# A change to a kernel

A Trainium2 kernel in Tile for eight cores. Each change is traced through the code before it is run; then its result is given, and at the end why.

## The inputs

From the reference program:

~~~python
D_MODEL = 1024
BATCH = 1
SEQ = 4096
DEPTH = 1
POOL_WIDTH = D_MODEL
POOL_WINDOWS = (2, 4, 8, 16)
N_POOL_GROUPS = len(POOL_WINDOWS)
POOL_GROUP_DIM = POOL_WIDTH // N_POOL_GROUPS
MLSTM_WIDTH = D_MODEL
N_HEADS = 4
HEAD_DIM = MLSTM_WIDTH // N_HEADS
QKV_BLOCK = 4
N_QKV_BLOCKS = MLSTM_WIDTH // QKV_BLOCK
CONV_K = 4
CHUNK = 128
MIX_WIDTH = POOL_WIDTH + MLSTM_WIDTH
IN_WIDTH = 2 * POOL_WIDTH + 3 * MLSTM_WIDTH
EPS = 1e-6
kernel_name = "hybrid_pool_mlstm_parallel_heads"
_first_inputs = setup_float32
_narrow_inputs = setup_float32
~~~

The reference program's inputs, by name, type and shape, before any split over the cores:

~~~text
x: bfloat16 [1, 4096, 1024]
norm_w: bfloat16 [1, 1024]
w_in: bfloat16 [1, 1024, 5120]
pool_w: bfloat16 [1, 4, 256, 256]
pool_scale: bfloat16 [1, 1024]
conv_w: bfloat16 [1, 4, 1024]
conv_b: bfloat16 [1, 1024]
w_q: bfloat16 [1, 256, 4, 4]
w_k: bfloat16 [1, 256, 4, 4]
w_v: bfloat16 [1, 256, 4, 4]
w_if: bfloat16 [1, 3072, 8]
b_if: bfloat16 [1, 8]
mh_norm_w: bfloat16 [1, 1024]
m_skip: bfloat16 [1, 1024]
w_out: bfloat16 [1, 2048, 1024]
final_norm_w: bfloat16 [1024]
~~~

## The kernel

This version passes the check below.

~~~python
import math
from contextlib import ExitStack
import concourse.bass as bass
import concourse.tile as tile
from concourse import mybir
from concourse.libnrt import PhysicalAddress, get_dma_mask_from_physical, logical_to_physical_core_id
ACT = mybir.ActivationFunctionType
ALU = mybir.AluOpType
BF = mybir.dt.bfloat16
F32 = mybir.dt.float32
ET = mybir.EngineType
D = 1024
ROWS = 512
HALO = 16
NT = 4
NH = 4
KT = 8
WINS = (2, 4, 8, 16)
EPS = 1e-6
GROUPS = [list(range(8))]
LN16 = math.log(16.0)
PK = 262
SIG, SIL, LNE = "sigmoid_and_others", "silu_and_others", "natural_log_exp_and_others"
def input_shard_spec():
    return {"x": (None, ("core_a", "core_b", "hbm"), None)}
def kernel(tc: tile.TileContext, ins: dict, outs: list) -> None:
    nc = tc.nc
    with ExitStack() as es:
        es.enter_context(
            tc.manual_schedule(engines={ET.PE, ET.Activation, ET.DVE, ET.Pool, ET.SP})
        )
        body(tc, nc, ins, outs, es)
def body(tc, nc, ins, outs, es):
    out = outs[0]
    x = ins["x"][0]
    w_in = ins["w_in"][0].rearrange("(k p) n -> p k n", p=128)
    w_out = ins["w_out"][0].rearrange("(k p) n -> p k n", p=128)
    V, S, T, G = nc.vector, nc.scalar, nc.tensor, nc.gpsimd
    cst = es.enter_context(tc.tile_pool(name="cst", bufs=1))
    per = es.enter_context(tc.tile_pool(name="per", bufs=1))
    rot = es.enter_context(tc.tile_pool(name="rot", bufs=2))
    pps = es.enter_context(tc.tile_pool(name="pps", bufs=8, space=bass.MemoryType.PSUM))
    def ps(shape, dt=F32):
        return pps.tile(shape, dt, tag="ps", name="ps")
    S.preload_act_table_set(SIG)
    xs_t = []
    def wblk(src):
        t = rot.tile([128, KT, 512], BF, tag="w", bufs=5, name="wb")
        h = KT // 2
        nc.sync.dma_start(out=t[:, 0:h, :], in_=src[:, 0:h, :])
        nc.sync.dma_start(out=t[:, h:KT, :], in_=src[:, h:KT, :])
        return t
    wb = {}
    def win(nm, i):
        c = {"px": 0, "pz": 1, "mx": 2, "mz": 3, "mo": 4}[nm] * D + i * 512
        wb[nm, i] = wblk(w_in[:, :, c : c + 512])
    def ldx(t):
        xt = per.tile([128, D], BF, name=f"x{t}")
        nc.sync.dma_start(out=xt[:], in_=x[t * 128 : (t + 1) * 128, :])
        xs_t.append(xt)
    nwT = cst.tile([128, KT], BF, name="nwT")
    vecs = cst.tile([64, 128], BF, name="vecs")
    ldx(0)
    ldx(1)
    w_mo0 = rot.tile([128, KT, 512], BF, tag="w", bufs=5, name="wb")
    wb["mo", 0] = w_mo0
    nc.sync.dma_start(out=w_mo0[:, 0:4, :], in_=w_in[:, 0:4, 4 * D : 4 * D + 512])
    with nc.allow_non_contiguous_dma(reason="small"):
        nc.sync.dma_start(out=nwT[:], in_=ins["norm_w"][0].rearrange("(k p) -> p k", p=128))
    ldx(2)
    nc.sync.dma_start(out=w_mo0[:, 4:8, :], in_=w_in[:, 4:8, 4 * D : 4 * D + 512])
    ldx(3)
    for row, nm in ((0, "conv_w"), (32, "conv_b"), (40, "pool_scale"), (48, "mh_norm_w"), (56, "m_skip")):
        if nm == "conv_w":
            nc.sync.dma_start(out=vecs[0:32, :], in_=ins[nm][0].rearrange("j (k p) -> (j k) p", p=128))
        else:
            nc.sync.dma_start(out=vecs[row : row + 8, :], in_=ins[nm][0].rearrange("(k p) -> k p", p=128))
    wsm = {}
    for nm in ("w_q", "w_k", "w_v"):
        t = cst.tile([128, KT, 4], BF, name=nm + "_s")
        nc.sync.dma_start(out=t[:], in_=ins[nm][0].rearrange("(k n) c d -> (n c) k d", n=32))
        wsm[nm] = t
    win("mo", 1)
    wif = cst.tile([128, 24, 8], BF, name="wif")
    nc.sync.dma_start(out=wif[:], in_=ins["w_if"][0].rearrange("(k p) g -> p k g", p=128))
    bi = cst.tile([36, 1], BF, name="bi")
    bsrc = ins["b_if"][0].rearrange("(g h) -> g h", h=4)
    nc.sync.dma_start(out=bi[0:4, :], in_=bsrc[0].unsqueeze(1))
    nc.sync.dma_start(out=bi[32:36, :], in_=bsrc[1].unsqueeze(1))
    win("mx", 0)
    win("mx", 1)
    win("pz", 0)
    pw = cst.tile([128, 4, 2, 256], BF, tag="pw", name="pw")
    nc.sync.dma_start(out=pw[:], in_=ins["pool_w"][0].rearrange("g (k p) d -> p g k d", p=128))
    zw = rot.tile([128, 512], BF, tag="xs", bufs=3, name="zw")
    V.memset(zw[:], 0.0)
    for _ in range(3):
        zp = ps([128, 512])
        for j in range(4):
            T.matmul(zp[:], lhsT=zw[:, 0:128], rhs=zw[:], start=(j == 0), stop=(j == 3))
    msk = cst.tile([128, 8], F32, name="msk")
    V.memset(msk[:], 1.0)
    V.memset(msk[:, 0:1], 0.0)
    pidv = V.partition_id()
    hm = cst.tile([128, 1], F32, name="hm")
    V.tensor_copy(out=hm[:], in_=msk[:, bass.ds(pidv, 1)])
    ihm = cst.tile([128, 1], F32, name="ihm")
    V.tensor_scalar(out=ihm[:], in0=hm[:], scalar1=-1.0, scalar2=1.0, op0=ALU.mult, op1=ALU.add)
    epsb = cst.tile([128, 1], F32, name="epsb")
    V.memset(epsb[:], EPS)
    ones4 = cst.tile([4, 128], F32, name="ones4")
    V.memset(ones4[:], 1.0)
    ident = cst.tile([128, 128], BF, name="ident")
    G.memset(ident[:], 0.0)
    eul = cst.tile([128, 1], F32, name="eul")
    G.memset(eul[:], math.e)
    mhalf = cst.tile([128, 1], F32, name="mhalf")
    G.memset(mhalf[:], -0.5)
    G.affine_select(
        out=ident[:], in_=ident[:], compare_op=ALU.not_equal, fill=1.0, base=0,
        pattern=[[-1, 128]], channel_multiplier=1,
    )
    ss = cst.tile([128, 5], F32, name="ss")
    rs = cst.tile([128, 5], F32, name="rs")
    bmask = cst.tile([128, 32], BF, name="bmask")
    def rms_stats(xt, n, c):
        jk = rot.tile([128, D], BF, tag="xs", bufs=3, name="jk")
        S.activation(out=jk[:n, :], in_=xt[:n, :], func=ACT.Square, accum_out=ss[:n, c : c + 1])
        G.tensor_scalar(
            out=rs[:n, c : c + 1], in0=ss[:n, c : c + 1], scalar1=1.0 / D, scalar2=EPS,
            op0=ALU.mult, op1=ALU.add,
        )
        G.tensor_tensor(out=rs[:n, c : c + 1], in0=rs[:n, c : c + 1], in1=mhalf[:n, :], op=ALU.pow)
    def rms_apply(xt, n, c):
        xn = rot.tile([128, D], BF, tag="xs", bufs=3, name="xn")
        V.tensor_scalar_mul(out=xn[:n, :], in0=xt[:n, :], scalar1=rs[:n, c : c + 1])
        return xn
    uT = per.tile([128, KT, HALO + ROWS], BF, tag="uT", name="uT")
    sg = per.tile([128, NT, D], BF, name="sg")
    def urow(t, k):
        return uT[:, k, HALO + t * 128 : HALO + (t + 1) * 128]
    def mo_proj(t, i):
        p = ps([128, 512])
        for k in range(KT):
            T.matmul(p[:], lhsT=urow(t, k), rhs=wb["mo", i][:, k, :], start=(k == 0), stop=(k == KT - 1))
        return p
    def mo_act(p, t, i):
        S.activation(out=sg[:, t, i * 512 : (i + 1) * 512], in_=p[:], func=ACT.Sigmoid)
    def trans_mm(xn, n):
        p = ps([128, KT, n], BF)
        for k in range(KT):
            T.transpose(p[:, k, :], xn[:n, k * 128 : (k + 1) * 128], ident[:n, :n])
        return p
    def trans_ev(p, n, c0):
        for h in range(2):
            V.tensor_mul(
                uT[:, h * 4 : h * 4 + 4, c0 : c0 + n], p[:, h * 4 : h * 4 + 4, :],
                nwT[:, h * 4 : h * 4 + 4].unsqueeze(2).to_broadcast([128, 4, n]),
            )
    rms_stats(xs_t[0], 128, 0)
    rms_stats(xs_t[1], 128, 1)
    xn = rms_apply(xs_t[0], 128, 0)
    tp0 = trans_mm(xn, 128)
    xn = rms_apply(xs_t[1], 128, 1)
    trans_ev(tp0, 128, HALO)
    tp1 = trans_mm(xn, 128)
    trans_ev(tp1, 128, HALO + 128)
    rms_stats(xs_t[2], 128, 2)
    p0 = mo_proj(0, 0)
    xn = rms_apply(xs_t[2], 128, 2)
    tp2 = trans_mm(xn, 128)
    trans_ev(tp2, 128, HALO + 256)
    rms_stats(xs_t[3], 128, 3)
    mo_act(p0, 0, 0)
    p1 = mo_proj(1, 0)
    xn = rms_apply(xs_t[3], 128, 3)
    tp3 = trans_mm(xn, 128)
    mo_act(p1, 1, 0)
    trans_ev(tp3, 128, HALO + 384)
    p2 = mo_proj(2, 0)
    mo_act(p2, 2, 0)
    p3 = mo_proj(3, 0)
    mo_act(p3, 3, 0)
    G.memset(bmask[:], 1.0)
    G.affine_select(
        out=bmask[:], in_=bmask[:], compare_op=ALU.is_ge, fill=0.0, base=0,
        pattern=[[-4, 32]], channel_multiplier=1,
    )
    G.affine_select(
        out=bmask[:], in_=bmask[:], compare_op=ALU.is_ge, fill=0.0, base=3,
        pattern=[[4, 32]], channel_multiplier=-1,
    )
    bd = {}
    for nm in ("w_q", "w_k", "w_v"):
        t = cst.tile([128, KT, 32, 4], BF, tag=nm + "_bd", name=nm + "_bd")
        G.tensor_tensor(
            out=t[:],
            in0=wsm[nm][:].unsqueeze(2).to_broadcast([128, KT, 32, 4]),
            in1=bmask[:].unsqueeze(1).unsqueeze(3).to_broadcast([128, KT, 32, 4]),
            op=ALU.mult,
        )
        bd[nm] = t[:].rearrange("p k n d -> p k (n d)")
    vT = cst.tile([128, 64], F32, name="vT")
    p = ps([128, 64], BF)
    T.transpose(p[:], vecs[:], ident[:64, :64])
    V.tensor_copy(out=vT[:], in_=p[:])
    convw = lambda j, k: vT[:, j * 8 + k : j * 8 + k + 1]
    convb = lambda k: vT[:, 32 + k : 33 + k]
    pscale = lambda k: vT[:, 40 + k : 41 + k]
    mhw = lambda k: vT[:, 48 + k : 49 + k]
    skipw = lambda k: vT[:, 56 + k : 57 + k]
    gx = cst.tile([128, KT, 36], BF, name="gx")
    gm = cst.tile([128, KT, 36], BF, name="gm")
    G.memset(gx[:], 0.0)
    G.memset(gm[:], 0.0)
    bdT = {}
    def fold_T(nm):
        p = ps([128, KT, 128], BF)
        for k in range(KT):
            T.transpose(p[:, k, :], bd[nm][:, k, :], ident[:])
        t = rot.tile([128, KT, 128], BF, tag="xs", bufs=3, name="bdT")
        S.copy(out=t[:], in_=p[:])
        bdT[nm] = t
    def fold_mm(dst, parts):
        p = ps([128, KT, 8])
        for k in range(KT):
            for j, (nm, o) in enumerate(parts):
                T.matmul(p[:, k, :], lhsT=bdT[nm][:, k, :], rhs=wif[:, o + k, :],
                         start=(j == 0), stop=(j == len(parts) - 1))
        V.tensor_copy(out=dst[:, :, 0:4], in_=p[:, :, 0:4])
        V.tensor_copy(out=dst[:, :, 32:36], in_=p[:, :, 4:8])
    mqk = cst.tile([128, KT, 128], BF, tag="w_q_bd", name="mqk")
    def fold_qk():
        for i in range(2):
            p = ps([128, 4, 128])
            for k in range(4):
                T.matmul(p[:, k, :], lhsT=bdT["w_q"][:, i * 4 + k, :], rhs=bdT["w_k"][:, i * 4 + k, :],
                         start=True, stop=True)
            V.tensor_copy(out=mqk[:, i * 4 : i * 4 + 4, :], in_=p[:])
    for t in range(NT):
        mo_act(mo_proj(t, 1), t, 1)
    S.preload_act_table_set(SIL)
    win("pz", 1)
    win("px", 0)
    Bd, Bo, Bh, Ch, Cl = {}, {}, {}, {}, {}
    corr = cst.tile([128, 4, HALO], F32, name="corr")
    G.memset(corr[:], 0.0)
    for g, w in enumerate(WINS):
        for t in range(w - 1):
            G.memset(corr[:, g, t : t + 1], float(w) / (t + 1) - 1.0)
    G.tensor_scalar(
        out=corr[:].rearrange("p g t -> p (g t)"), in0=corr[:].rearrange("p g t -> p (g t)"),
        scalar1=ihm[:, 0:1], scalar2=1.0, op0=ALU.mult, op1=ALU.mult,
    )
    for g, w in enumerate(WINS):
        b = cst.tile([128, 128], BF, name=f"Bd{g}")
        G.memset(b[:], 1.0 / w)
        G.affine_select(out=b[:], in_=b[:], compare_op=ALU.is_ge, fill=0.0, base=0,
                        pattern=[[1, 128]], channel_multiplier=-1)
        G.affine_select(out=b[:], in_=b[:], compare_op=ALU.is_ge, fill=0.0, base=w - 1,
                        pattern=[[-1, 128]], channel_multiplier=1)
        c32 = cst.tile([128, HALO], F32, tag="c32", bufs=2, name="c32")
        G.tensor_tensor(out=c32[:], in0=b[:, 0:HALO], in1=corr[:, g, :], op=ALU.mult)
        ch = cst.tile([128, HALO], BF, name=f"Ch{g}")
        G.tensor_copy(out=ch[:], in_=c32[:])
        cl_ = cst.tile([128, HALO], BF, name=f"Cl{g}")
        G.tensor_tensor(out=cl_[:], in0=c32[:], in1=ch[:], op=ALU.subtract)
        G.tensor_tensor(out=b[:], in0=b[:], in1=ident[:], op=ALU.subtract)
        bo = cst.tile([128, HALO], BF, name=f"Bo{g}")
        G.memset(bo[:], 1.0 / w)
        G.affine_select(out=bo[:], in_=bo[:], compare_op=ALU.is_ge, fill=0.0, base=w - 1 - 128,
                        pattern=[[-1, HALO]], channel_multiplier=1)
        bh = cst.tile([HALO, HALO], BF, name=f"Bh{g}")
        G.memset(bh[:], 1.0 / w)
        G.affine_select(out=bh[:], in_=bh[:], compare_op=ALU.is_ge, fill=0.0, base=w - 1 - HALO,
                        pattern=[[-1, HALO]], channel_multiplier=1)
        Bd[g], Bo[g], Bh[g], Ch[g], Cl[g] = b, bo, bh, ch, cl_
    identf = cst.tile([4, 4], F32, name="identf")
    G.tensor_copy(out=identf[:], in_=ident[0:4, 0:4])
    sel = cst.tile([4, 4, 128], BF, name="sel")
    G.tensor_copy(out=sel[:], in_=identf[:].unsqueeze(2).to_broadcast([4, 4, 128]))
    def proj_T(wt, mcol):
        p = ps([128, ROWS])
        for k in range(KT):
            T.matmul(p[:], lhsT=wt[:, k, mcol * 128 : (mcol + 1) * 128], rhs=uT[:, k, HALO:],
                     start=(k == 0), stop=(k == KT - 1))
        return p
    mxs = per.tile([128, KT * (HALO + ROWS)], BF, tag="mxs", name="mxs")
    mxT = mxs[:].rearrange("p (k s) -> p k s", k=KT)
    xcT = per.tile([128, KT, ROWS], BF, tag="xcT", name="xcT")
    yp = per.tile([128, KT, ROWS], BF, name="yp")
    def conv(m):
        acc = rot.tile([128, ROWS], F32, tag="f2", bufs=4, name="acc")
        V.tensor_scalar(out=acc[:], in0=mxT[:, m, HALO:], scalar1=convw(3, m), scalar2=convb(m),
                        op0=ALU.mult, op1=ALU.add)
        for j in (2, 1, 0):
            V.scalar_tensor_tensor(
                out=acc[:], in0=mxT[:, m, HALO - 3 + j : HALO - 3 + j + ROWS],
                scalar=convw(j, m), in1=acc[:], op0=ALU.mult, op1=ALU.add,
            )
        return acc
    def gather8(dst, src):
        with tc.collective(replica_groups=GROUPS, shared_outs=[dst[:]], sems=1) as cc:
            inc = cc.remote_dma_broadcast_einops(
                dst[:], src[:], remote_sem=cc.sems[0], repeat="R p f -> S p R f"
            )
            cc.wait_inc(cc.sems[0], inc, acquire=[dst[:]])
    mxe = per.tile([128, 8, KT * 4], BF, name="mxe")
    mxh = per.tile([128, KT * 4], BF, name="mxh")
    pxs = per.tile([128, KT * HALO], BF, name="pxs")
    before = (pidv + 7) % 8
    G.memset(mxT[:, :, 0:HALO], 0.0)
    prev = None
    for i in range(2):
        for mm in range(4):
            m = i * 4 + mm
            p = proj_T(wb["mx", i], mm)
            S.copy(out=mxT[:, m, HALO:], in_=p[:])
            if prev is not None:
                S.activation(out=xcT[:, m - 1, :], in_=prev[:], func=ACT.Silu)
            prev = conv(m)
            if m == 3:
                fold_T("w_q")
                fold_T("w_k")
            if m == 4:
                fold_T("w_v")
            if m == 6:
                fold_mm(gx, (("w_q", 0), ("w_k", 8)))
            if m == 7:
                fold_mm(gm, (("w_v", 16),))
                fold_qk()
    win("px", 1)
    win("mz", 0)
    G.tensor_copy(out=mxh[:].rearrange("p (k s) -> p k s", k=KT), in_=mxT[:, :, HALO + ROWS - 4 :])
    gather8(mxe, mxh)
    def conv_head():
        V.tensor_scalar_mul(
            out=mxT[:, :, HALO - 4 : HALO],
            in0=mxe[:, bass.ds(before, 1), :].rearrange("p o (k s) -> p (o k) s", k=KT), scalar1=hm[:, 0:1],
        )
        hd = cst.tile([128, 2, KT, 3], F32, name="hd")
        cw = lambda j: vT[:, j * 8 : j * 8 + 8].unsqueeze(2).to_broadcast([128, KT, 3])
        for j in (3, 2, 1, 0):
            V.tensor_mul(hd[:, 0 if j == 3 else 1], mxT[:, :, HALO - 3 + j : HALO + j], cw(j))
            V.tensor_add(hd[:, 0], hd[:, 0], cw(4) if j == 3 else hd[:, 1])
        S.activation(out=xcT[:, :, 0:3], in_=hd[:, 0], func=ACT.Silu)
    qT = per.tile([128, KT, ROWS], BF, tag="qT", name="qT")
    B1 = per.tile([128, KT, ROWS], BF, name="B1")
    kr = per.tile([128, 4 * D], BF, name="kr")
    krow = kr[:].rearrange("p (t d) -> p t d", t=NT)
    A1 = per.tile([128, KT, ROWS], BF, name="A1")
    V1 = per.tile([128, NT, NH, 257], BF, name="V1")
    swv = per.tile([128, 5120], BF, name="swv")
    wV = swv[:, 0 : NT * NH * 257].rearrange("p (t h e) -> p t h e", t=NT, h=NH)
    send1 = per.tile([128, 8, PK], BF, tag="pk1", name="send1")
    recv1 = per.tile([128, 8, PK], BF, tag="pk2", name="recv1")
    send2 = per.tile([128, 8, PK], BF, tag="pk4", name="send2")
    G.memset(V1[:, :, :, 256:257], 1.0)
    G.memset(send1[:, :, 256:258], 0.0)
    G.memset(send2[:, 0, 0:258], 0.0)
    G.memset(send2[:, :, 256:PK], 0.0)
    cols = cst.tile([128, NT, 3, 4], F32, name="cols")
    cmB = cst.tile([128, NH, ROWS], BF, name="cmB")
    acol = cst.tile([128, NT, 4], F32, name="acol")
    wcol = cst.tile([128, NT, 4], F32, name="wcol")
    def vrows(t, i):
        p = ps([128, 512])
        for mm in range(4):
            m = i * 4 + mm
            T.matmul(p[:, mm * 128 : (mm + 1) * 128], lhsT=mxT[:, m, HALO + t * 128 : HALO + (t + 1) * 128],
                     rhs=bd["w_v"][:, m, :], start=True, stop=True)
        S.copy(out=V1[:, t, 2 * i : 2 * i + 2, 0:256], in_=p[:].rearrange("p (h e) -> p h e", h=2))
    for m in range(KT):
        p = proj_T(wb["pz", m // 4], m % 4)
        if m == 1:
            S.activation(out=xcT[:, 7, :], in_=prev[:], func=ACT.Silu)
        S.activation(out=yp[:, m, :], in_=p[:], func=ACT.Silu)
        vrows(m // 2, m % 2)
        if m == 3:
            win("mz", 1)
        if m == 6:
            conv_head()
    S.preload_act_table_set(LNE)
    wo = {}
    def ldwo(kh, i):
        wo[kh, i] = wblk(w_out[:, kh * 8 : (kh + 1) * 8, i * 512 : (i + 1) * 512])
    ldwo(0, 0)
    gp = ps([36, ROWS])
    for m in range(KT):
        T.matmul(gp[:], lhsT=gm[:, m, :], rhs=mxT[:, m, HALO:], start=(m == 0), stop=False)
    for m in range(KT):
        T.matmul(gp[:], lhsT=gx[:, m, :], rhs=xcT[:, m, :], start=False, stop=(m == KT - 1))
    bif = cst.tile([36, 1], F32, name="bif")
    V.tensor_copy(out=bif[0:4, :], in_=bi[0:4, :])
    V.tensor_copy(out=bif[32:36, :], in_=bi[32:36, :])
    g_i = rot.tile([4, ROWS], F32, tag="f2", bufs=4, name="g_i")
    g_f = rot.tile([4, ROWS], F32, tag="f2", bufs=4, name="g_f")
    g_l = rot.tile([4, ROWS], F32, tag="f2", bufs=4, name="g_l")
    g_b = rot.tile([4, ROWS], F32, tag="f2", bufs=4, name="g_b")
    V.tensor_scalar_add(out=g_f[:], in0=gp[32:36, :], scalar1=bif[32:36, 0:1])
    V.tensor_scalar_add(out=g_i[:], in0=gp[0:4, :], scalar1=bif[0:4, 0:1])
    S.activation(out=g_l[:], in_=g_f[:], func=ACT.Abs)
    S.activation(out=g_l[:], in_=g_l[:], func=ACT.Exp, scale=-1.0)
    S.activation(out=g_l[:], in_=g_l[:], func=ACT.Ln, bias=1.0)
    V.scalar_tensor_tensor(out=g_f[:], in0=g_f[:], scalar=0.0, in1=g_l[:], op0=ALU.min, op1=ALU.subtract)
    V.tensor_tensor_scan(
        out=g_b[:], data0=ones4[:, 0:1].to_broadcast([4, ROWS]), data1=g_f[:], initial=0.0,
        op0=ALU.mult, op1=ALU.add,
    )
    V.tensor_sub(g_i[:], g_i[:], g_b[:])
    cm = cst.tile([4, ROWS], BF, name="cm")
    V.tensor_tensor_scan(out=cm[:], data0=g_i[:], data1=g_i[:], initial=-1.0e30, op0=ALU.max, op1=ALU.max)
    dg = cst.tile([4, 2, 4], F32, name="dg")
    V.tensor_scalar_mul(out=dg[:, 0, :], in0=identf[:], scalar1=g_b[:, ROWS - 1 : ROWS])
    cml = cst.tile([4, 1], F32, name="cml")
    V.tensor_copy(out=cml[:], in_=cm[:, ROWS - 1 : ROWS])
    V.tensor_scalar_mul(out=dg[:, 1, :], in0=identf[:], scalar1=cml[:])
    def qk(m):
        p = ps([128, ROWS])
        T.matmul(p[:], lhsT=mqk[:, m, :], rhs=xcT[:, m, :], start=True, stop=True)
        S.copy(out=qT[:, m, :], in_=p[:])
    def krows(t, i):
        p = ps([128, 512], BF)
        for mm in range(4):
            m = i * 4 + mm
            T.transpose(p[:, mm * 128 : (mm + 1) * 128], xcT[:, m, t * 128 : (t + 1) * 128], ident[:])
        (V.tensor_copy if i == 0 else S.copy)(out=krow[:, t, i * 512 : (i + 1) * 512], in_=p[:])
    pxr = mxs[:, 0 : NT * D].rearrange("p (t d) -> p t d", t=NT)
    pxh = per.tile([128, D], BF, tag="xh", name="pxh")
    def px_rows(t, i, cp_=S.copy):
        p = ps([128, 512])
        for k in range(KT):
            T.matmul(p[:], lhsT=urow(t, k), rhs=wb["px", i][:, k, :], start=(k == 0), stop=(k == KT - 1))
        cp_(out=pxr[:, t, i * 512 : (i + 1) * 512], in_=p[:])
    def px_send():
        p = ps([128, KT, HALO])
        for m in range(KT):
            T.matmul(p[:, m, :], lhsT=pxr[:, 3, m * 128 : (m + 1) * 128], rhs=ident[:, 128 - HALO : 128],
                     start=True, stop=True)
        V.tensor_copy(out=pxs[:], in_=p[:].rearrange("p k s -> p (k s)"))
        pxe = rot.tile([128, 8, KT * HALO], BF, tag="f2", bufs=4, name="pxe")
        gather8(pxe, pxs)
        return pxe
    def px_recv(pxe):
        V.tensor_scalar_mul(out=pxs[:], in0=pxe[:, bass.ds(before, 1), :].rearrange("p o f -> p (o f)"),
                            scalar1=hm[:, 0:1])
        p = ps([HALO, KT, 128], BF)
        for m in range(KT):
            T.transpose(p[:, m, :], pxs[:, m * HALO : (m + 1) * HALO], ident[:])
        S.copy(out=pxh[:HALO, :], in_=p[:].rearrange("p m c -> p (m c)"))
    for m in range(2):
        qk(m)
    px_rows(3, 0)
    for m in range(2, 4):
        qk(m)
    px_rows(3, 1)
    for m in range(4, 6):
        qk(m)
    cp = ps([128, NT, 2, 4])
    cp2 = ps([128, NT, 4], BF)
    for t in range(NT):
        for j, src in enumerate((g_i, g_b)):
            T.transpose(cp[:, t, j, :], src[:, t * 128 : (t + 1) * 128], identf[:])
        T.transpose(cp2[:, t, :], cm[:, t * 128 : (t + 1) * 128], ident[:4, :4])
    pg = ps([128, 2, 4])
    T.matmul(pg[:].rearrange("p a h -> p (a h)"), lhsT=ones4[:, 0:128], rhs=dg[:].rearrange("p a h -> p (a h)"),
             start=True, stop=True)
    GA = cst.tile([128, 2, 4], F32, name="GA")
    V.tensor_copy(out=GA[:], in_=pg[:])
    V.tensor_copy(out=cols[:, :, 0:2, :], in_=cp[:])
    V.tensor_scalar_add(out=acol[:], in0=cols[:, :, 0, :], scalar1=-LN16)
    V.tensor_sub(wcol[:], acol[:], GA[:, 1, :].unsqueeze(1).to_broadcast([128, NT, 4]))
    S.activation(out=wcol[:], in_=wcol[:], func=ACT.Exp)
    for t in range(NT):
        for i in range(2):
            krows(t, i)
    pxe = px_send()
    px_rows(0, 0)
    for m in range(6, 8):
        qk(m)
    for h in (0, 1):
        for t in range(NT):
            V.tensor_scalar_mul(out=wV[:, t, h, :], in0=V1[:, t, h, :], scalar1=wcol[:, t, h : h + 1])
    for t in range(NT):
        G.tensor_scalar(out=wV[:, t, 3, :], in0=V1[:, t, 3, :], scalar1=wcol[:, t, 3:4], scalar2=1.0,
                        op0=ALU.mult, op1=ALU.mult)
    V.tensor_copy(out=cols[:, :, 2, :], in_=cp2[:])
    for j, c in ((1, 258), (0, 260)):
        V.tensor_copy(
            out=send1[:, :, c : c + 2].bitcast(F32).rearrange("p (h e) f -> p h (e f)", h=4),
            in_=GA[:, j, :].unsqueeze(2).to_broadcast([128, 4, 2]),
        )
    px_rows(1, 0)
    for t in range(NT):
        V.tensor_scalar_mul(out=wV[:, t, 2, :], in0=V1[:, t, 2, :], scalar1=wcol[:, t, 2:3])
    for h in range(NH):
        for dh in range(2):
            p = ps([128, 257])
            for t in range(NT):
                T.matmul(p[:], lhsT=krow[:, t, h * 256 + dh * 128 : h * 256 + (dh + 1) * 128],
                         rhs=wV[:, t, h, :], start=(t == 0), stop=(t == NT - 1))
            S.copy(out=send1[:, 2 * h + dh, 0:257], in_=p[:])
        if h == 1:
            px_recv(pxe)
    def a2a(dst, src):
        with tc.collective(replica_groups=GROUPS, shared_outs=[dst[:]], sems=1) as cc:
            inc = cc.remote_dma_broadcast_einops(
                dst[:], src[:], remote_sem=cc.sems[0], rearrange="R p S f -> S p R f"
            )
            cc.wait_inc(cc.sems[0], inc, acquire=[dst[:]])
    a2a(recv1, send1)
    S.preload_act_table_set(SIL)
    def mz(m):
        p = proj_T(wb["mz", m // 4], m % 4)
        S.activation(out=A1[:, m, :], in_=p[:], func=ACT.Silu)
        V.scalar_tensor_tensor(out=B1[:, m, :], in0=xcT[:, m, :], scalar=skipw(m), in1=A1[:, m, :],
                               op0=ALU.mult, op1=ALU.mult)
        V.tensor_scalar_mul(out=A1[:, m, :], in0=A1[:, m, :], scalar1=mhw(m))
    def cmb(h):
        p = ps([128, ROWS])
        T.matmul(p[:], lhsT=sel[:, h, :], rhs=cm[:], start=True, stop=True)
        V.tensor_copy(out=cmB[:, h, :], in_=p[:])
    st = cst.tile([128, 8, 2], F32, name="st")
    mp = cst.tile([128, 9], F32, name="mp")
    sA = cst.tile([128, 8], F32, name="sA")
    sG = cst.tile([128, 8], F32, name="sG")
    mx8 = cst.tile([128, 8], F32, name="mx8")
    dec = cst.tile([128, 2, 8], F32, name="dec")
    recv2 = per.tile([128, 8, PK], BF, tag="pk1", name="recv2")
    def owner_gates():
        V.memset(mp[:, 0:1], 0.0)
        V.tensor_copy(out=st[:], in_=recv1[:, :, 258:262].bitcast(F32))
        V.tensor_copy(out=sA[:], in_=st[:, :, 0])
        V.tensor_copy(out=sG[:], in_=st[:, :, 1])
        V.tensor_tensor_scan(out=mp[:, 1:9], data0=sA[:], data1=sG[:], initial=0.0, op0=ALU.max, op1=ALU.add)
        V.tensor_max(mx8[:], mp[:, 0:8], sA[:])
        V.tensor_sub(dec[:, 1, :], sA[:], mx8[:])
        V.tensor_sub(dec[:, 0, :], mp[:, 0:8], mx8[:])
        V.tensor_copy(out=send2[:, :, 258:260].bitcast(F32), in_=mp[:, 0:8].unsqueeze(2))
        G.tensor_tensor(out=dec[:, 1, 0:7], in0=eul[:].to_broadcast([128, 7]), in1=dec[:, 1, 0:7], op=ALU.pow)
        G.tensor_tensor(out=dec[:, 0, 1:7], in0=eul[:].to_broadcast([128, 6]), in1=dec[:, 0, 1:7], op=ALU.pow)
    sc_t, cl_t = {}, {}
    def own_scale(r):
        sc_t[r] = rot.tile([128, 257], F32, tag="pst", bufs=4, name="sc")
        S.activation(out=sc_t[r][:], in_=recv1[:, r, 0:257], func=ACT.Copy, scale=dec[:, 1, r : r + 1])
    def own_step(r):
        if r == 0:
            cl_t[r] = sc_t[r]
        else:
            cl_t[r] = rot.tile([128, 257], F32, tag="hh", bufs=4, name="cl")
            V.scalar_tensor_tensor(out=cl_t[r][:], in0=cl_t[r - 1][:], scalar=dec[:, 0, r : r + 1], in1=sc_t[r][:],
                                   op0=ALU.mult, op1=ALU.add)
        G.tensor_copy(out=send2[:, r + 1, 0:257], in_=cl_t[r][:])
    mz(0)
    cmb(0)
    cmb(1)
    owner_gates()
    mz(1)
    cmb(2)
    cmb(3)
    mz(2)
    for r in range(3):
        own_scale(r)
        own_step(r)
    mz(3)
    for r in range(3, 7):
        own_scale(r)
        own_step(r)
    a2a(recv2, send2)
    mz(4)
    mz(5)
    mz(6)
    dts = {}
    def pool_d(m, cp_):
        g = m // 2
        c = slice(m * 128, (m + 1) * 128)
        p = ps([128, ROWS])
        for t in range(NT):
            o = t * 128
            T.matmul(p[:, o : o + 128], lhsT=pxr[:, t, c], rhs=Bd[g][:], start=True, stop=False)
            if t == 0:
                T.matmul(p[:, 0:HALO], lhsT=pxh[:HALO, c], rhs=Bh[g][:], start=False, stop=False)
                T.matmul(p[:, 0:HALO], lhsT=pxr[:, 0, c], rhs=Ch[g][:], start=False, stop=False)
                T.matmul(p[:, 0:HALO], lhsT=pxr[:, 0, c], rhs=Cl[g][:], start=False, stop=True)
            else:
                T.matmul(p[:, o : o + HALO], lhsT=pxr[:, t - 1, c], rhs=Bo[g][:], start=False, stop=True)
        dts[m] = rot.tile([128, ROWS], BF, tag="dT", bufs=4, name="dt_")
        cp_(out=dts[m][:], in_=p[:])
    def pool_y(g):
        for mo in range(2):
            py = ps([128, ROWS])
            for kk in range(2):
                T.matmul(py[:], lhsT=pw[:, g, kk, mo * 128 : (mo + 1) * 128], rhs=dts[2 * g + kk][:],
                         start=(kk == 0), stop=(kk == 1))
            c = 2 * g + mo
            V.scalar_tensor_tensor(out=yp[:, c, :], in0=py[:], scalar=pscale(c), in1=yp[:, c, :],
                                   op0=ALU.mult, op1=ALU.mult)
    mz(7)
    S.preload_act_table_set(LNE)
    mpr = cst.tile([128, 4], F32, name="mpr")
    V.tensor_copy(
        out=mpr[:].unsqueeze(2),
        in_=recv2[:].rearrange("p (h e) f -> p h e f", h=4)[:, :, 0, 258:260].bitcast(F32),
    )
    enm = cst.tile([128, NT, 4], F32, name="enm")
    V.tensor_max(enm[:], cols[:, :, 2, :], mpr[:].unsqueeze(1).to_broadcast([128, NT, 4]))
    V.tensor_add(enm[:], enm[:], cols[:, :, 1, :])
    S.activation(out=enm[:], in_=enm[:], func=ACT.Exp, scale=-1.0)
    soff = [0, 512, 896, 1152]
    sw = lambda h, j: swv[:, h * 1280 + soff[j] : h * 1280 + soff[j] + 512 - 128 * j]
    Mbs = {}
    qb = lambda m: kr[:].rearrange("p (k s) -> p k s", k=KT)[:, m, :]
    Mfs = {}
    def wmax(h):
        Mfs[h] = rot.tile([128, ROWS], F32, tag="f2", bufs=4, name="Mb")
        V.tensor_scalar_max(out=Mfs[h][:], in0=cmB[:, h, :], scalar1=mpr[:, h : h + 1])
    def wexp(h):
        Mb = Mfs[h]
        beta = rot.tile([128, ROWS], BF, tag="beta", bufs=4, name="beta")
        for j in range(NT):
            S.activation(out=sw(h, j), in_=Mb[:, j * 128 :], func=ACT.Exp, scale=-1.0,
                         bias=acol[:, j, h : h + 1])
            G.affine_select(out=sw(h, j)[:, 0:128], in_=sw(h, j)[:, 0:128], compare_op=ALU.is_ge, fill=0.0,
                            base=0, pattern=[[1, 128]], channel_multiplier=-1)
        S.activation(out=beta[:], in_=Mb[:], func=ACT.Exp, scale=-1.0, bias=mpr[:, h : h + 1])
        Mbs[h] = beta
    def scores(h):
        for j in range(NT):
            n = ROWS - 128 * j
            sp = ps([128, n])
            for dh in range(2):
                T.matmul(sp[:], lhsT=xcT[:, 2 * h + dh, j * 128 : (j + 1) * 128],
                         rhs=qT[:, 2 * h + dh, j * 128 :], start=(dh == 0), stop=(dh == 1))
            V.tensor_mul(sw(h, j), sp[:], sw(h, j))
    def qbeta(h):
        for dh in range(2):
            G.tensor_tensor(out=qb(2 * h + dh), in0=qT[:, 2 * h + dh, :], in1=Mbs[h][:], op=ALU.mult)
    outv = out[0].rearrange("(r t p) d -> t p r d", r=8, t=NT)
    lnst = {}
    def o_mm(t, h):
        op_ = ps([128, 257])
        for j in range(t + 1):
            T.matmul(op_[:], lhsT=sw(h, j)[:, (t - j) * 128 : (t - j + 1) * 128],
                     rhs=V1[:, j, h, :], start=(j == 0), stop=False)
        for dh in range(2):
            T.matmul(op_[:], lhsT=qb(2 * h + dh)[:, t * 128 : (t + 1) * 128],
                     rhs=recv2[:, 2 * h + dh, 0:257], start=False, stop=(dh == 1))
        return op_
    lnp = {}
    def ln_a(t, ops):
        den = rot.tile([128, 4], F32, tag="den", bufs=2, name="den")
        for h in range(NH):
            S.activation(out=den[:, h : h + 1], in_=ops[h][:, 256:257], func=ACT.Abs)
        V.tensor_max(den[:], den[:], enm[:, t, :])
        V.reciprocal(out=den[:], in_=den[:])
        mv = rot.tile([128, 4, 2], F32, tag="mv", bufs=2, name="mv")
        bs = rot.tile([128, 4, 6], F32, tag="bs", bufs=2, name="bs")
        hhs = []
        for h in range(NH):
            hh = rot.tile([128, 257], F32, tag="hh", bufs=4, name="hh")
            V.scalar_tensor_tensor(out=hh[:, 0:256], in0=ops[h][:, 0:256], scalar=den[:, h : h + 1],
                                   in1=sg[:, t, h * 256 : (h + 1) * 256], op0=ALU.mult, op1=ALU.mult)
            hhs.append(hh)
        for h in range(NH):
            V.bn_stats(out=bs[:, h, :], in_=hhs[h][:, 0:256])
        for h in range(NH):
            V.bn_aggr(out=mv[:, h, :], in_=bs[:, h, :])
        lnp[t] = (hhs, mv)
    def ln_r(t):
        mv = lnp[t][1]
        rsd = rot.tile([128, 4], F32, tag="rsd", bufs=2, name="rsd")
        S.activation(out=rsd[:], in_=mv[:, :, 1], func=ACT.Ln, bias=epsb[:])
        S.activation(out=rsd[:], in_=rsd[:], func=ACT.Exp, scale=-0.5)
        lnp[t] += (rsd,)
    def ln_b(t, on_act=2):
        hhs, mv, rsd = lnp[t]
        hn = rot.tile([128, D], BF, tag="xs", bufs=3, name="hn")
        nmr = rot.tile([128, 4], F32, tag="nmr", bufs=2, name="nmr")
        V.scalar_tensor_tensor(out=nmr[:], in0=mv[:, :, 0], scalar=-1.0, in1=rsd[:], op0=ALU.mult, op1=ALU.mult)
        for h in range(NH):
            o = hn[:, h * 256 : (h + 1) * 256]
            if h >= NH - on_act:
                S.activation(out=o, in_=hhs[h][:, 0:256], func=ACT.Identity, scale=rsd[:, h : h + 1], bias=nmr[:, h : h + 1])
            else:
                V.tensor_scalar(out=o, in0=hhs[h][:, 0:256], scalar1=mv[:, h, 0:1], scalar2=rsd[:, h : h + 1],
                                op0=ALU.subtract, op1=ALU.mult)
        lnst[t] = hn
    def tp_mm(t):
        tp = ps([128, KT, 128], BF)
        for k in range(KT):
            T.transpose(tp[:, k, :], lnst[t][:, k * 128 : (k + 1) * 128], ident[:])
        return tp
    def mix(t, tp):
        for hf in range(2):
            if hf == 1 and t > 0:
                out_st(t - 1, 0)
            a1s = A1[:, hf * 4 : hf * 4 + 4, t * 128 : (t + 1) * 128]
            V.tensor_mul(a1s, tp[:, hf * 4 : hf * 4 + 4, :], a1s)
            V.tensor_add(a1s, a1s, B1[:, hf * 4 : hf * 4 + 4, t * 128 : (t + 1) * 128])
        if t > 0:
            out_st(t - 1, 1)
    def op_pool(t, i, ks=range(8), po=None):
        po = po or ps([128, 512])
        for k in ks:
            T.matmul(po[:], lhsT=yp[:, k, t * 128 : (t + 1) * 128], rhs=wo[0, i][:, k, :],
                     start=(k == 0), stop=False)
        return po
    def op_ml(t, i, po):
        for k in range(8):
            T.matmul(po[:], lhsT=A1[:, k, t * 128 : (t + 1) * 128], rhs=wo[1, i][:, k, :],
                     start=False, stop=(k == 7))
    osq_t, oh_t = {}, {}
    def out_acc(t, i, po):
        if i == 0:
            osq_t[t] = rot.tile([128, 2], F32, tag="osq", bufs=2, name="osq")
            oh_t[t] = []
        o = rot.tile([128, 512], F32, tag="f2", bufs=4, name="o")
        V.tensor_add(o[:], po[:], xs_t[t][:, i * 512 : (i + 1) * 512])
        jk = rot.tile([128, 512], BF, tag="W", bufs=1, name="jk2")
        S.activation(out=jk[:], in_=o[:], func=ACT.Square, accum_out=osq_t[t][:, i : i + 1])
        oh_t[t].append(o)
    CH3 = ((0, 512), (512, 256), (768, 256))
    def pool_last(c, w):
        t = NT - 1
        po = ps([128, w])
        for k in range(8):
            T.matmul(po[:], lhsT=yp[:, k, t * 128 : (t + 1) * 128],
                     rhs=wo[0, c // 512][:, k, c % 512 : c % 512 + w], start=(k == 0), stop=False)
        T.matmul(po[:], lhsT=ident[:], rhs=xs_t[t][:, c : c + w], start=False, stop=False)
        return po
    def out_last(po):
        t = NT - 1
        osq = rot.tile([128, 4], F32, tag="osq4", bufs=1, name="osq4")
        bs_ = rot.tile([128, 2], F32, tag="osb", bufs=1, name="osb")
        orr = rot.tile([128, 1], F32, tag="orr", bufs=2, name="orr")
        for j, (c, w) in enumerate(CH3):
            for k in range(8):
                T.matmul(po[j][:], lhsT=A1[:, k, t * 128 : (t + 1) * 128],
                         rhs=wo[1, c // 512][:, k, c % 512 : c % 512 + w], start=False, stop=(k == 7))
            jk = rot.tile([128, 512], BF, tag="W", bufs=1, name="jk2")
            S.activation(out=jk[:, 0:w], in_=po[j][:], func=ACT.Square, accum_out=osq[:, j : j + 1])
        V.tensor_add(bs_[:, 0:1], osq[:, 0:1], osq[:, 1:2])
        V.tensor_scalar(out=bs_[:, 1:2], in0=bs_[:, 0:1], scalar1=1.0 / D, scalar2=EPS, op0=ALU.mult, op1=ALU.add)
        S.activation(out=orr[:], in_=osq[:, 2:3], func=ACT.Ln, scale=1.0 / D, bias=bs_[:, 1:2])
        S.activation(out=orr[:], in_=orr[:], func=ACT.Exp, scale=-0.5)
        for j, c, o, w in ((0, 0, 0, 256), (0, 256, 256, 256), (1, 0, 512, 256), (2, 0, 768, 256)):
            V.scalar_tensor_tensor(out=xs_t[t][:, o : o + w], in0=po[j][:, c : c + w], scalar=orr[:, 0:1],
                                   in1=fwb[:, o : o + w], op0=ALU.mult, op1=ALU.mult)
        on_t.append(xs_t[t])
    def out_fin(t):
        osq = osq_t[t]
        orr = rot.tile([128, 1], F32, tag="orr", bufs=2, name="orr")
        V.tensor_add(orr[:], osq[:, 0:1], osq[:, 1:2])
        S.activation(out=orr[:], in_=orr[:], func=ACT.Ln, scale=1.0 / D, bias=epsb[:])
        S.activation(out=orr[:], in_=orr[:], func=ACT.Exp, scale=-0.5)
        orr_t[t] = orr
        on_t.append(xs_t[t])
    orr_t = {}
    def out_st(t, i):
        V.scalar_tensor_tensor(out=xs_t[t][:, i * 512 : (i + 1) * 512], in0=oh_t[t][i][:], scalar=orr_t[t][:, 0:1],
                               in1=fwb[:, i * 512 : (i + 1) * 512], op0=ALU.mult, op1=ALU.mult)
    on_t = []
    ops0 = []
    px_rows(2, 0)
    ldwo(0, 1)
    for h in range(NH):
        wmax(h)
    px_rows(0, 1, V.tensor_copy)
    wexp(0)
    px_rows(1, 1, V.tensor_copy)
    wexp(1)
    qbeta(0)
    px_rows(2, 1, V.tensor_copy)
    ldwo(1, 0)
    ldwo(1, 1)
    wexp(2)
    qbeta(1)
    scores(0)
    pool_d(0, V.tensor_copy)
    pool_d(1, V.tensor_copy)
    wexp(3)
    qbeta(2)
    qbeta(3)
    scores(1)
    pool_y(0)
    pool_d(2, S.copy)
    pool_d(3, S.copy)
    scores(2)
    pool_y(1)
    scores(3)
    pool_d(4, S.copy)
    pool_d(5, S.copy)
    for h in range(NH):
        ops0.append(o_mm(0, h))
    ln_a(0, ops0)
    pool_d(6, S.copy)
    pool_d(7, S.copy)
    pool_y(2)
    pool_y(3)
    fwb = cst.tile([128, D], BF, tag="pw", name="fwb")
    nc.sync.dma_start(out=fwb[:], in_=ins["final_norm_w"][:].partition_broadcast(128))
    ln_r(0)
    ln_b(0)
    for t in range(NT):
        if t < 3:
            if t == 0:
                po = [op_pool(t, 0, range(6)), op_pool(t, 1, range(6))]
                op_pool(t, 0, range(6, 8), po[0])
                op_pool(t, 1, range(6, 8), po[1])
            else:
                po = [op_pool(t, 0), op_pool(t, 1)]
            tp = tp_mm(t)
            nx = [o_mm(t + 1, h) for h in range(NH)]
        else:
            po = [pool_last(*CH3[0])]
            tp = tp_mm(t)
            po += [pool_last(*c) for c in CH3[1:]]
        mix(t, tp)
        if t < 3:
            op_ml(t, 0, po[0])
            op_ml(t, 1, po[1])
            ln_a(t + 1, nx)
            ln_r(t + 1)
            out_acc(t, 0, po[0])
            ln_b(t + 1, 2)
            out_acc(t, 1, po[1])
            out_fin(t)
        else:
            out_last(po)
    pieces = [(t, c, 512) for t in range(2) for c in (0, 512)]
    pieces += [(t, c, 256) for t in (2, 3) for c in range(0, D, 256)]
    dpool = es.enter_context(tc.tile_pool(name="gath", bufs=1, space=bass.MemoryType.DRAM))
    gath = dpool.tile([8 * ROWS, D], BF, name="gath", addr_space="Local")
    gv = gath[:].rearrange("(r t p) d -> t r p d", r=8, t=NT)
    ov = out[0].rearrange("(r t p) d -> t r p d", r=8, t=NT)
    land = {}
    for n, tg in (((2, 0), "uT"), ((2, 1), "mxs"), ((3, 0), "xcT"), ((3, 1), "qT")):
        land[n] = per.tile([128, 8, 512], BF, tag=tg, name=f"land{n[0]}{n[1]}")
    with tc.collective(
        replica_groups=GROUPS, shared_outs=[gath[:]] + [b[:] for b in land.values()], sems=len(pieces)
    ) as cc:
        for arm in tc.SwitchCoreId([ET.Pool, ET.SP]):
            base = arm.logical - arm.logical % 8
            r = arm.logical % 8
            phys = [logical_to_physical_core_id(base + j, arm.node_id_4) for j in range(8)]
            dst = PhysicalAddress.from_phys(phys[0], node_id=arm.node_id_4)
            total = sum(bin(get_dma_mask_from_physical(q, phys[0])).count("1") for q in phys[1:])
            if r == 0:
                cc.wait_entry_barrier(synchronizes=[gath[:]] + [b[:] for b in land.values()])
            own = lambda t, c, w: nc.sync.dma_start(out=ov[t][0][:, c : c + w], in_=on_t[t][:, c : c + w])
            for n, (t, c, w) in enumerate(pieces):
                ld = land.get((t, c // 512))
                lc = slice(c % 512, c % 512 + w)
                if r == 0:
                    if t == 3 and c == 0:
                        own(t, 0, 512)
                        own(t, 512, 512)
                    got = gv[t][1:, :, c : c + w] if ld is None else ld[:, 1:, lc]
                    cc.wait_inc(cc.sems[n], total, acquire=[got])
                    if ld is None:
                        nc.sync.dma_start(out=ov[t][1:, :, c : c + w], in_=got)
                    else:
                        nc.sync.dma_start(out=ov[t][1:, :, c : c + w].rearrange("r p d -> p r d"), in_=got)
                    if t < 3 and c + w == D:
                        own(t, 0, D)
                    continue
                there = gv[t][r][:, c : c + w] if ld is None else ld[:, r, lc]
                cc.remote_dma(
                    there, on_t[t][:, c : c + w], remote_sem=cc.sems[n],
                    pid=dst.pnc, routing_id=dst.rid,
                    dma_engine_mask=get_dma_mask_from_physical(phys[r], phys[0]),
                )
~~~

## The check

Each version is built for the chip and then run in the instruction-level simulator with its race detector on. The run must end, and the outputs must be finite and agree with the reference within bounds. A version can fail by a data race, a semaphore race, a deadlock, NaN or inf, wrong values, a read of memory that it has not written, or a refusal by the build. The simulator fills memory that was never written with NaN and refuses most reads of bytes that still belong to an earlier tile. Tile gives a tile its slot at its first write; tiles of one tag take their slots in the order in which the code first writes them, while other ready work may be reordered; a deadlock over slots is found when the kernel is built. The race detector takes semaphore waits and drains, with what follows from them, as order. Queue order serves between TensorE's matmuls and transposes, except in the row-tile case below; on another engine it does not order a compute instruction's write after an earlier compute instruction's read, whatever the distance. It also counts as data races, when nothing orders them, two engines on one PSUM bank and 32-partition quadrant, reads included; two matmuls from different row tiles of one tiling mode into one bank and quadrant; and two Pool instructions in which different Q7 cores both read or both write the same 16 partitions, the cores being counted from each operand's start partition. A wait on an engine's compute instruction covers its earlier compute instructions. Most reads of SBUF or PSUM bytes last written under another tensor's name are refused, padding included.

## Change 1, to the kernel above

~~~diff
--- before.py
+++ after.py
@@ -89,9 +89,13 @@
     nc.sync.dma_start(out=bi[32:36, :], in_=bsrc[1].unsqueeze(1))
     win("mx", 0)
     win("mx", 1)
-    win("pz", 0)
+    A1 = per.tile([128, KT, ROWS], BF, name="A1")
+    pid = nc.sync.partition_id()
+    wps = A1[:, 2:4, :].rearrange("p a s -> p (a s)")
+    nc.sync.dma_start(out=wps.unsqueeze(1), in_=w_in[:, bass.ds(pid, 1), 0:D])
     pw = cst.tile([128, 4, 2, 256], BF, tag="pw", name="pw")
     nc.sync.dma_start(out=pw[:], in_=ins["pool_w"][0].rearrange("g (k p) d -> p g k d", p=128))
+    win("pz", 0)
     zw = rot.tile([128, 512], BF, tag="xs", bufs=3, name="zw")
     V.memset(zw[:], 0.0)
     for _ in range(3):
@@ -236,12 +240,12 @@
             for k in range(4):
                 T.matmul(p[:, k, :], lhsT=bdT["w_q"][:, i * 4 + k, :], rhs=bdT["w_k"][:, i * 4 + k, :],
                          start=True, stop=True)
-            V.tensor_copy(out=mqk[:, i * 4 : i * 4 + 4, :], in_=p[:])
+            S.copy(out=mqk[:, i * 4 : i * 4 + 4, :], in_=p[:])
     for t in range(NT):
         mo_act(mo_proj(t, 1), t, 1)
     S.preload_act_table_set(SIL)
     win("pz", 1)
-    win("px", 0)
+    wb["px", 0] = rot.tile([128, KT, 512], BF, tag="w", bufs=5, name="wpx0")
     Bd, Bo, Bh, Ch, Cl = {}, {}, {}, {}, {}
     corr = cst.tile([128, 4, HALO], F32, name="corr")
     G.memset(corr[:], 0.0)
@@ -305,6 +309,19 @@
                 dst[:], src[:], remote_sem=cc.sems[0], repeat="R p f -> S p R f"
             )
             cc.wait_inc(cc.sems[0], inc, acquire=[dst[:]])
+    def fold_px():
+        p = ps([128, KT, 128], BF)
+        for k in range(KT):
+            T.transpose(p[:, k, :], wps[:, k * 128 : (k + 1) * 128], ident[:])
+        wt = A1[:, 4:6, :].rearrange("p a s -> p (a s)").rearrange("p (k r) -> p k r", k=KT)
+        S.copy(out=wt, in_=p[:])
+        for i in range(2):
+            p = ps([128, 2, 256])
+            for g in range(2):
+                for kk in range(2):
+                    T.matmul(p[:, g, :], lhsT=wt[:, 4 * i + 2 * g + kk, :], rhs=pw[:, 2 * i + g, kk, :],
+                             start=(kk == 0), stop=(kk == 1))
+            S.copy(out=A1[:, i, :], in_=p[:].rearrange("p g d -> p (g d)"))
     mxe = per.tile([128, 8, KT * 4], BF, name="mxe")
     mxh = per.tile([128, KT * 4], BF, name="mxh")
     pxs = per.tile([128, KT * HALO], BF, name="pxs")
@@ -319,17 +336,27 @@
             if prev is not None:
                 S.activation(out=xcT[:, m - 1, :], in_=prev[:], func=ACT.Silu)
             prev = conv(m)
+            if m == 1:
+                fold_px()
             if m == 3:
                 fold_T("w_q")
                 fold_T("w_k")
             if m == 4:
                 fold_T("w_v")
+                wb["px", 1] = rot.tile([128, KT, 512], BF, tag="w", bufs=5, name="wpx1")
+                with tc.collective(
+                    replica_groups=GROUPS, shared_outs=[wb["px", 0][:], wb["px", 1][:]], sems=2
+                ) as cc:
+                    for j in range(2):
+                        inc = cc.remote_dma_broadcast_einops(
+                            wb["px", j][:], A1[:, j, :], remote_sem=cc.sems[j], repeat="R p f -> S p R f"
+                        )
+                        cc.wait_inc(cc.sems[j], inc, acquire=[wb["px", j][:]])
             if m == 6:
                 fold_mm(gx, (("w_q", 0), ("w_k", 8)))
             if m == 7:
                 fold_mm(gm, (("w_v", 16),))
                 fold_qk()
-    win("px", 1)
     win("mz", 0)
     G.tensor_copy(out=mxh[:].rearrange("p (k s) -> p k s", k=KT), in_=mxT[:, :, HALO + ROWS - 4 :])
     gather8(mxe, mxh)
@@ -348,7 +375,6 @@
     B1 = per.tile([128, KT, ROWS], BF, name="B1")
     kr = per.tile([128, 4 * D], BF, name="kr")
     krow = kr[:].rearrange("p (t d) -> p t d", t=NT)
-    A1 = per.tile([128, KT, ROWS], BF, name="A1")
     V1 = per.tile([128, NT, NH, 257], BF, name="V1")
     swv = per.tile([128, 5120], BF, name="swv")
     wV = swv[:, 0 : NT * NH * 257].rearrange("p (t h e) -> p t h e", t=NT, h=NH)
@@ -454,8 +480,12 @@
     for m in range(2, 4):
         qk(m)
     px_rows(3, 1)
-    for m in range(4, 6):
+    for m in range(4, 8):
         qk(m)
+    pxe = px_send()
+    for t in range(NT):
+        for i in range(2):
+            krows(t, i)
     cp = ps([128, NT, 2, 4])
     cp2 = ps([128, NT, 4], BF)
     for t in range(NT):
@@ -471,13 +501,7 @@
     V.tensor_scalar_add(out=acol[:], in0=cols[:, :, 0, :], scalar1=-LN16)
     V.tensor_sub(wcol[:], acol[:], GA[:, 1, :].unsqueeze(1).to_broadcast([128, NT, 4]))
     S.activation(out=wcol[:], in_=wcol[:], func=ACT.Exp)
-    for t in range(NT):
-        for i in range(2):
-            krows(t, i)
-    pxe = px_send()
     px_rows(0, 0)
-    for m in range(6, 8):
-        qk(m)
     for h in (0, 1):
         for t in range(NT):
             V.tensor_scalar_mul(out=wV[:, t, h, :], in0=V1[:, t, h, :], scalar1=wcol[:, t, h : h + 1])
@@ -570,8 +594,7 @@
     mz(4)
     mz(5)
     mz(6)
-    dts = {}
-    def pool_d(m, cp_):
+    def pool_d(m):
         g = m // 2
         c = slice(m * 128, (m + 1) * 128)
         p = ps([128, ROWS])
@@ -584,17 +607,8 @@
                 T.matmul(p[:, 0:HALO], lhsT=pxr[:, 0, c], rhs=Cl[g][:], start=False, stop=True)
             else:
                 T.matmul(p[:, o : o + HALO], lhsT=pxr[:, t - 1, c], rhs=Bo[g][:], start=False, stop=True)
-        dts[m] = rot.tile([128, ROWS], BF, tag="dT", bufs=4, name="dt_")
-        cp_(out=dts[m][:], in_=p[:])
-    def pool_y(g):
-        for mo in range(2):
-            py = ps([128, ROWS])
-            for kk in range(2):
-                T.matmul(py[:], lhsT=pw[:, g, kk, mo * 128 : (mo + 1) * 128], rhs=dts[2 * g + kk][:],
-                         start=(kk == 0), stop=(kk == 1))
-            c = 2 * g + mo
-            V.scalar_tensor_tensor(out=yp[:, c, :], in0=py[:], scalar=pscale(c), in1=yp[:, c, :],
-                                   op0=ALU.mult, op1=ALU.mult)
+        V.scalar_tensor_tensor(out=yp[:, m, :], in0=p[:], scalar=pscale(m), in1=yp[:, m, :],
+                               op0=ALU.mult, op1=ALU.mult)
     mz(7)
     S.preload_act_table_set(LNE)
     mpr = cst.tile([128, 4], F32, name="mpr")
@@ -661,6 +675,9 @@
             V.scalar_tensor_tensor(out=hh[:, 0:256], in0=ops[h][:, 0:256], scalar=den[:, h : h + 1],
                                    in1=sg[:, t, h * 256 : (h + 1) * 256], op0=ALU.mult, op1=ALU.mult)
             hhs.append(hh)
+        lnp[t] = (hhs, mv, bs)
+    def ln_s(t):
+        hhs, mv, bs = lnp[t]
         for h in range(NH):
             V.bn_stats(out=bs[:, h, :], in_=hhs[h][:, 0:256])
         for h in range(NH):
@@ -776,27 +793,24 @@
     wexp(2)
     qbeta(1)
     scores(0)
-    pool_d(0, V.tensor_copy)
-    pool_d(1, V.tensor_copy)
+    pool_d(0)
+    pool_d(1)
     wexp(3)
     qbeta(2)
     qbeta(3)
     scores(1)
-    pool_y(0)
-    pool_d(2, S.copy)
-    pool_d(3, S.copy)
+    pool_d(2)
+    pool_d(3)
     scores(2)
-    pool_y(1)
+    pool_d(4)
     scores(3)
-    pool_d(4, S.copy)
-    pool_d(5, S.copy)
     for h in range(NH):
         ops0.append(o_mm(0, h))
+    pool_d(5)
     ln_a(0, ops0)
-    pool_d(6, S.copy)
-    pool_d(7, S.copy)
-    pool_y(2)
-    pool_y(3)
+    pool_d(6)
+    ln_s(0)
+    pool_d(7)
     fwb = cst.tile([128, D], BF, tag="pw", name="fwb")
     nc.sync.dma_start(out=fwb[:], in_=ins["final_norm_w"][:].partition_broadcast(128))
     ln_r(0)
@@ -820,6 +834,7 @@
             op_ml(t, 0, po[0])
             op_ml(t, 1, po[1])
             ln_a(t + 1, nx)
+            ln_s(t + 1)
             ln_r(t + 1)
             out_acc(t, 0, po[0])
             ln_b(t + 1, 2)
~~~

### Trace

1. Hunks in order.
   - (a) `A1` moves up. SP reads `partition_id`, a DMA with `bass.ds(pid, 1)` fills `A1[:, 2:4]`, and `win("pz", 0)` goes after `pw`.
   - (b) `fold_qk` copies on ACT.
   - (c) `win("px", 0)` becomes an unwritten tile of tag "w".
   - (d) `fold_px` is new: one bf16 PSUM tile and two fp32 ones, writing `A1[:, 4:6]`, `A1[:, 0]` and `A1[:, 1]`.
   - (e) `fold_px` runs at m=1, a two-semaphore collective runs at m=4, and `win("px", 1)` goes.
   - (f) `qk(4..7)`, `px_send` and `krows` move before the `cp` transposes.
   - (g) `pool_y` and tag "dT" go; `pool_d` writes `yp`.
   - (h) `ln_a` is split into `ln_a` and `ln_s`, and the tail order changes.

2. The new load. `w_in` is `p k n`, so `w_in[:, bass.ds(pid, 1), 0:D]` is [128,1,1024], against `wps.unsqueeze(1)` = [128,1,1024]. The id lies in 0..7, since `msk[:, bass.ds(pidv, 1)]` has eight columns. Each core holds rows pid·128..+127 of the px weights. The AP takes its partitions from dim 0 of `A1`, two 512 rows joined contiguously. Nothing writes `A1` before it.

3. Is the folded weight the right matrix? `p[:, k, :]` is the transpose of columns k·128..+127, giving `wt[c, k, r]`.
   - For i=0, g=0 the blocks are 0 and 1 against `pw[:, 0, kk, :]`. For i=0, g=1 they are 2 and 3 against group 1. For i=1, g=1 they are 6 and 7 against group 3.
   - Block 2·(2i+g)+kk matches `g (k p) d -> p g k d`. The output [128 rows, 256] lands at columns (2i+g)·256, so `A1[:, i, :]` holds columns i·512..+511. The indices agree.

4. PSUM legality in `fold_px`. The first tile is 8·128·2 = 2048 bytes, one bank; transposes write bf16 with unit step and even length. The second is 2·256·4 = 2048 bytes.
   - Does `start` of g=1 spoil g=0? By the Trainium skill's PSUM page, `first_mm` clears bits over the bank and leaves data. The g=0 group has already taken both its matmuls, so its sums stay.
   - Copies run on ACT, which may read PSUM.

5. Who writes what `fold_px` reads? `wps` and `pw` come by SP DMAs with no earlier tile in those slots; `ident` comes from Pool. The PE waits for them at m=1. SP needs nothing from that point to reach them: its earlier transfers are the first four "w" tiles and constants. There is no cycle.

6. Tag "w", five slots. First writes: mo0, mo1, mx0, mx1, pz0, pz1, px0, px1, mz0, mz1, then the four `wo`.
   - pz1 needs mo0, finished by the first `mo_proj` set. px0 needs mo1, read last by `mo_proj(3, 1)`. px1 needs mx0, read last at m=3, and the collective is written at m=4.
   - mz0 needs mx1 (m=7). mz1 needs pz0, read through m=3 of the pz loop. `ldwo(0, 0)` takes pz1 after that loop. `ldwo(0, 1)` follows `px_rows(2, 0)`, the last px0 read; `ldwo(1, 0)` follows `px_rows(2, 1)`; `ldwo(1, 1)` follows all `mz`. Every release precedes its taker.

7. Remote landing. Could a peer write px0 while a core still reads mo1? Both tiles are in `shared_outs`, the same declaration through which `pxe`, a rotating tile, receives remote bytes. `repeat="R p f -> S p R f"` puts source R at `dst[:, R, :]`, and the source is rows R·128, so `wb["px", i][:, k, :]` is k-block k, as `px_rows` expects. Each j has its own semaphore, and its `wait_inc` acquires that tile before the PE reads it.

8. Source reuse: `mz(0)` rewrites `A1[:, 0]`, which the broadcast reads. `mz(0)` comes after `a2a(recv1, send1)`. A peer's data there follows its wait for px data in the code, which implies this core's reads had landed. The source is also an ordinary tile operand, tracked as `pxs` is when `px_recv` rewrites it. The scratch in `A1[:, 2:6]` is read only by PE matmuls before, and those are tracked.

9. If one engine blocks in the new wait, does anything before it need that engine later? It needs `A1` copies (ACT, m=1), mo1 and mx0 releases (PE). `bd`, `bmask`, `Bd` and `corr` are all built earlier on Pool. `mxh` comes after the wait and feeds only `conv_head`. No cycle appears.

10. `mqk` on ACT: its slot is tag `w_q_bd`, released by the `fold_T("w_q")` transposes at m=3. ACT reaches the copies after m=7's work; PE's matmuls need `bdT`, copied earlier on ACT. Nothing circular.

11. Moved `px_send`. Tag "f2" has four slots, held by `g_i, g_f, g_l, g_b`. `pxe` is now first written before the `cp` transposes that read `g_i` and `g_b`. Does it starve?
    - `g_l` ends at the `ALU.min`/`subtract` instruction and `g_f` at the first scan, both earlier, so two slots are free.
    - Even were it to take `g_i`'s slot, the gather and what stands behind it on Pool would wait. PE continues through `krows` to the `cp` transposes, since nothing there needs `pxe`; the first need is `px_recv` at h=1. This does not deadlock.

12. Data for the moved lines: `px_send` reads `pxr[:, 3, :]`, both halves written by `px_rows(3, 0)` and `(3, 1)`. `mxs` was last read as `mxT` by `vrows` and the `gp` matmuls, earlier. `krows` reads complete `xcT`, with its head from `conv_head`. `wcol` still comes before the `wV` products.

13. Algebra of `pool_d`. Pooling, halo (`Bh`), boundary terms (`Ch`, `Cl`) and `Bo` act on tokens, and the weight acts on channels, so they commute inside a group. The halo now carries folded rows too. Window g = m//2 stays right because block m lies in group m//2 on both sides. Rounding moves from `dt_` to the folded weight; both are bf16, so the error is of similar size.

14. New operand: `scalar_tensor_tensor` with `in0=p` in PSUM and `yp` in SBUF has one PSUM tensor input, as allowed. Its output is SBUF.

15. `ln_s`: `ln_a` stores `(hhs, mv, bs)`; `ln_s` ends with the unchanged `lnp[t] = (hhs, mv)`, so `ln_r` makes a triple and `ln_b` unpacks three. It is called for 0 and for t+1. In the tail, four `ops0` banks plus one or two pool banks fit eight. `fwb` takes `pw`'s slot after its reads in `fold_px`.

16. Space falls by four "dT" tiles of 1024 bytes, with no added tile.

17. Weighing: no step left a fault. The riskiest access is the remote write into px0 and px1 over former weight slots; `shared_outs=[wb["px", 0][:], wb["px", 1][:]]` with the per-half `wait_inc` closes it. The remaining doubt lies in builder checks on the dynamic load and in rounding. The forecast is a pass.

Verdict before the run: it passes the check (chance of passing: 82 in 100).

### Result

The version passed the check.

## Why change 1 passed

A near version read memory that it had not written, or went out of bounds:

~~~text
concourse.bass_interp.WorkerFailure: Worker process crashed during simulation: 1 (exit code 1), 2 (exit code 1), 3 (exit code 1), 4 (exit code 1), 5 (exit code 1), 6 (exit code 1), 7 (exit code 1), 8 (exit code 1)
Worker 1 raised RuntimeError: Attempt to read data for sbuf tensor A1_148 (id: 21) accessed memory that's partially uninitialized
(The other workers' errors are in this exception's `raised`, and on stderr.)
~~~

From that version to this one:

~~~diff
--- before.py
+++ after.py
@@ -610,4 +610,6 @@
         V.scalar_tensor_tensor(out=yp[:, m, :], in0=p[:], scalar=pscale(m), in1=yp[:, m, :],
                                op0=ALU.mult, op1=ALU.mult)
+    mz(7)
+    S.preload_act_table_set(LNE)
     mpr = cst.tile([128, 4], F32, name="mpr")
     V.tensor_copy(
~~~

The easiest place to break is the first of `mix`'s reads of `A1` that covers block 7. It reads `A1[:, hf * 4 : hf * 4 + 4, ...]`, blocks 0 to 3 and then 4 to 7. The change moves `A1` up and uses it as scratch: the load fills blocks 2 and 3, `wt` fills 4 and 5, and `fold_px` fills 0 and 1. Blocks 6 and 7 get nothing there; their only writers before `mix` are `mz(6)` and `mz(7)`. `mz(7)` stands directly below the deleted `pool_y`, and this version keeps it.

The near version lacks `mz(7)` and the table preload. Its message says that a read of `A1_148` met memory "partially uninitialized". That fits blocks 4 to 6 written and block 7 not. The reading instruction is not named; in the code the first read that covers block 7 is the `V.tensor_mul(a1s, ...)` of the second half at t = 0. The rule, that a VectorE instruction may not read unwritten memory, comes from the stated check and the message.

The other new risk, px weights landing in slots that held mo1 and mx0, is declared through `shared_outs=`, and the pass shows no fault there; through `acquire=[wb["px", j][:]]` later local reads and writes of each half wait for its count.

On a chip. No chip run of this version is shown, and a pass in the simulator leaves that open.

The trace in hindsight. The forecast was right, but no step listed who writes `A1` blocks 6 and 7, which the near version turned on; step 8 treats only blocks 0 and 2 to 5.

Step 8 is false in "`mz(0)` comes after `a2a(recv1, send1)`" as an order: as called here, `wait_inc` itself holds no engine, and `mz(0)` does not touch `recv1`. Its second reason, the tracked source tile, remains.

Step 9 starts from a false premise, "If one engine blocks in the new wait": the new `wait_inc` executes nothing, and later accesses of px0 and px1 wait. Its conclusion, that there is no cycle, holds.

Step 5's "first four "w" tiles and constants" omits the four x tiles; its conclusion holds. Step 1 (f) is false for `qk(4)` and `qk(5)`, which already stood before the `cp` transposes; only `qk(6)` and `qk(7)` move there.

The pass settles the doubts in step 17 about the dynamic load and rounding.

To carry over. When a tile is moved up and used as scratch and code beside its later writers is deleted, list the writer of every block that a later wide read covers, since scratch writes may reach only some of them.
